# A change to a kernel

A Trainium2 kernel in raw Bass. Each change is traced through the code before it is run; then its result is given, and at the end why.

## The inputs

From the reference program:

~~~python
D_MODEL = 1024
BATCH = 1
SEQ = 256
DEPTH = 2
CHUNK = 64
Q_BLOCK = 128
ROPE_THETA = 10000.0
EPS = 1e-6
A_HEADS = 4
A_HEAD_DIM = 64
A_V_DIM = 2 * A_HEAD_DIM
B_HEADS = 8
B_KV_HEADS = 2
B_HEAD_DIM = 64
WINDOW = 128
WINDOW_CHUNKS = WINDOW // CHUNK
A_Q = A_HEADS * 2 * A_HEAD_DIM
A_K = A_HEADS * 2 * A_HEAD_DIM
A_V = A_HEADS * A_V_DIM
B_Q = B_HEADS * B_HEAD_DIM
B_K = B_KV_HEADS * B_HEAD_DIM
B_V = B_KV_HEADS * B_HEAD_DIM
L0_IN = A_Q + A_K + A_V + B_Q + B_K + B_V
L0_OUT = A_V + B_Q
L0_SPLIT = (A_Q, A_Q + A_K, A_Q + A_K + A_V, A_Q + A_K + A_V + B_Q,
            A_Q + A_K + A_V + B_Q + B_K)
C_HEADS = 16
C_Q_RANK = 256
C_KV_RANK = 128
C_NOPE = 64
C_ROPE = 32
C_V = 64
C_QK = C_NOPE + C_ROPE
C_IN = C_Q_RANK + C_KV_RANK + C_ROPE
C_OUT = C_HEADS * C_V
D_FF = 2816
N_EXPERTS = 8
TOP_K = 2
D_FF_EXPERT = 3584
kernel_name = "hybrid_diff_swa_mla_moe_trunk"
_drawn_inputs = setup_inputs
def setup_inputs(seed: int = 0) -> dict:
    key = jax.random.key(seed)
    ks = jax.random.split(key, 32)
    def w(k, shape, fan_in):
        return jax.random.normal(k, shape, jnp.float32) * fan_in ** -0.5
    def gain(k, n):
        return 1.0 + 0.05 * jax.random.normal(k, (n,), jnp.float32)
    return {
        "x": jax.random.normal(ks[0], (BATCH, SEQ, D_MODEL), jnp.float32),
        "l0_norm_attn": gain(ks[1], D_MODEL),
        "l0_w_in": w(ks[2], (D_MODEL, L0_IN), D_MODEL),
        "l0_a_q_norm": gain(ks[3], A_HEAD_DIM),
        "l0_a_k_norm": gain(ks[4], A_HEAD_DIM),
        "l0_a_lambda": 0.1 * jax.random.normal(ks[5], (4, A_HEAD_DIM), jnp.float32),
        "l0_a_subln": gain(ks[6], A_V_DIM),
        "l0_b_q_norm": gain(ks[7], B_HEAD_DIM),
        "l0_b_k_norm": gain(ks[8], B_HEAD_DIM),
        "l0_b_sinks": 0.5 * jax.random.normal(ks[9], (B_HEADS,), jnp.float32),
        "l0_w_out": w(ks[10], (L0_OUT, D_MODEL), L0_OUT),
        "l0_norm_ffn": gain(ks[11], D_MODEL),
        "l0_ffn_w_gu": w(ks[12], (D_MODEL, 2 * D_FF), D_MODEL),
        "l0_ffn_w_down": w(ks[13], (D_FF, D_MODEL), D_FF),
        "l1_norm_attn": gain(ks[14], D_MODEL),
        "l1_c_w_in": w(ks[15], (D_MODEL, C_IN), D_MODEL),
        "l1_c_q_lora_norm": gain(ks[16], C_Q_RANK),
        "l1_c_kv_lora_norm": gain(ks[17], C_KV_RANK),
        "l1_c_w_uq": w(ks[18], (C_Q_RANK, C_HEADS * C_QK), C_Q_RANK),
        "l1_c_w_ukv": w(ks[19], (C_KV_RANK, C_HEADS * (C_NOPE + C_V)), C_KV_RANK),
        "l1_c_q_norm": gain(ks[20], C_QK),
        "l1_c_k_norm": gain(ks[21], C_QK),
        "l1_c_w_out": w(ks[22], (C_OUT, D_MODEL), C_OUT),
        "l1_norm_ffn": gain(ks[23], D_MODEL),
        "l1_router": w(ks[24], (D_MODEL, N_EXPERTS), D_MODEL),
        "l1_exp_w_gu": w(ks[25], (N_EXPERTS, D_MODEL, 2 * D_FF_EXPERT), D_MODEL),
        "l1_exp_w_down": w(ks[26], (N_EXPERTS, D_FF_EXPERT, D_MODEL), D_FF_EXPERT),
    }
def setup_inputs(seed=0):
    import zlib
    import numpy as np
    out = dict(_drawn_inputs(seed))
    spreads = {}
    factors = {'l0_b_q_norm': 4.691,
     'l0_b_k_norm': 4.711,
     'l0_b_sinks': 8.0,
     'l1_c_q_lora_norm': 3.955,
     'l1_c_kv_lora_norm': 3.08,
     'l1_c_q_norm': 8.0,
     'l1_c_k_norm': 4.146}
    for name, (base, spread) in spreads.items():
        noise = np.random.default_rng([zlib.crc32(name.encode()), seed]).standard_normal(out[name].shape)
        drawn = base * np.exp(spread * noise) if base else spread * noise
        out[name] = __import__('jax').numpy.asarray(drawn.astype(out[name].dtype))
    for name, factor in factors.items():
        out[name] = (out[name] * factor).astype(out[name].dtype)
    return out
~~~

## The kernel

This version passes the check below. Parts that the changes do not touch are left out, as marked.

~~~python
import math
import numpy as np
import concourse.bass as bass
from concourse import mybir
from contextlib import ExitStack
P = 128
D = 1024
SEQ = 256
NT = SEQ // P
KC = D // P
CHUNK = 64
EPS = 1e-6
# ... lines 13 to 18 left out
C_HEADS, C_NOPE, C_ROPE, C_V = 16, 64, 32, 64
# ... lines 20 to 23 left out
NE, FFE = 8, 3584
LAM_INIT = 0.8 - 0.6 * math.exp(-0.3 * 0)
NEG = -1.0e30
COLS = 512
# ... lines 28 to 54 left out
        for kind in ("ffn_g", "ffn_u"):
# ... lines 56 to 63 left out
GROUP = 32
# ... lines 65 to 79 left out
NG = 3
# ... lines 81 to 94 left out
GATHERS = {0: (0, 1)} | {i0: (i0, i1) for i0, i1 in GATHER_AT.values()}
# ... lines 96 to 105 left out
    return max(i0 for i0 in GATHERS if i0 <= i)
# ... lines 107 to 120 left out
    return sum(TRANSFERS[k % NU] for k in range(last % HOMES, last + 1, HOMES))
def loop_transfers(n):
# ... lines 123 to 129 stand in the diff
SLAB = 16512
HI_AHEAD = (3, 4, 6)
LO_AHEAD = (5, 6)
U0 = len(STREAM)
SLAB_HOMES = 15
RING_FIRST = 2
HOME_OF = [14] + [(U0 - RING + i) % RING for i in range(RING_FIRST)]
HOME_OF += range(SLAB_HOMES, SLAB_HOMES + LATE_HOMES)
HOME_OF += [(U0 - RING + i) % RING for i in range(RING_FIRST, RING)]
# ... lines 139 to 147 left out
X_NORM0, X_MERGE0, X_NORM1 = 0, 4, 8
# ... lines 149 to 151 left out
X_MERGE1 = X_LORA + 2
X_NORM3 = X_MERGE1 + 4
# ... lines 154 to 164 stand in the diff
    if c1 - c0 == 1:
        m = n // 2 if n == PIECE else n
# ... lines 167 to 172 left out
R_NORM0, R_QK0, R_SUB, R_NORM1, R_NORM2, R_LORA, R_KQ1, R_NORM3 = 0, 2, 10, 12, 14, 16, 18, 22
R_COLS = [1, 1] + [n for n in IN0_HEADS for _ in range(NT)] + [4, 4, 1, 1, 1, 1, 2, 2, 16, 16, 16, 16, 1, 1]
R_OFF = [sum(R_COLS[:i]) for i in range(len(R_COLS))]
def build(nc, A):
    f32, f32r, i32 = mybir.dt.float32, mybir.dt.float32r, mybir.dt.int32
    ALU, ACT, AX = mybir.AluOpType, mybir.ActivationFunctionType, mybir.AxisListType
    ctx = ExitStack()
    with ctx:
        def sb(name, shape, dt=f32):
            return ctx.enter_context(nc.sbuf_tensor(name, shape, dt))
        def sem(name):
            return ctx.enter_context(nc.semaphore(name))
# ... lines 185 to 193 left out
        hT_hi = placed("hT_hi", [P, KC, SEQ], f32r, 12)
        hT_lo = placed("hT_lo", [P, KC, SEQ], f32r, 13)
# ... lines 196 to 198 left out
        stat = sb("stat", [P, sum(R_COLS)])
# ... lines 200 to 208 left out
        rw_gained = sb("rw_gained", [P, KC, GROUP])
        gains = sb("gains", [P, N_GAINS])
# ... lines 211 to 228 left out
        triu = arena1[:, 0:P]
        iota = arena1[:, P:2 * P]
        ones = arena1[:, 2 * P:3 * P]
        tie = arena1[:, 384:448].rearrange("p (e f) -> p e f", e=NE)
# ... lines 233 to 236 left out
        rt = arena1[:, 512:1024]
# ... lines 238 to 245 left out
        x_cols = arena3[:, 0:KC * SEQ].rearrange("p (c n) -> p c n", c=KC)
        logits_T = arena3[:, 2048:2048 + SEQ]
        idle = arena2[:, 0:COLS]
# ... lines 249 to 259 left out
        gate = arena3[:, 0:1536].rearrange("p (g n) -> p g n", g=NG)
# ... lines 261 to 279 left out
        PS = ctx.enter_context(nc.psum_tensor("PS", [P, 8, COLS], f32))
        def bank(b):
            return PS[:, b, :]
# ... lines 283 to 301 left out
        rstd_ready = sem("rstd_ready")
        ffn_scaled = sem("ffn_scaled")
        padded = sem("router_padded")
        x_copied = sem("x_copied")
        x_copied_odd = sem("x_copied_odd")
# ... lines 307 to 309 left out
        x_updated = sem("x_updated")
        transposed = sem("transposed")
        hi_split = sem("hi_split")
        lo_split = sem("lo_split")
# ... lines 314 to 328 left out
        probs_summed = sem("probs_summed")
# ... lines 330 to 339 left out
        routed = sem("routed")
        router_step = sem("router_step")
        logit_exp = sem("logit_exp")
# ... lines 343 to 368 left out
        def bc(ap, axis, n):
            shape = list(ap.shape)
            return ap.unsqueeze(axis).broadcast_to(shape[:axis] + [n] + shape[axis:])
        @block.sync
        def _(sp):
# ... lines 374 to 438 left out
        def _(pool):
            steps = [0]
            def link(ins):
                steps[0] += 1
                ins.then_inc(pool_step, 1)
                pool.wait_ge(pool_step, steps[0])
# ... lines 445 to 496 left out
            half = C_ROPE // 2
# ... lines 498 to 511 left out
            pool.dma_start(triu, A["triu"]).then_inc(moe_loaded, 16)
            pool.dma_start(iota, A["iota"]).then_inc(moe_loaded, 16)
            pool.dma_start(arena1[:, 384:448], A["tie"]).then_inc(moe_loaded, 16)
# ... lines 515 to 524 left out
        def _(a):
            steps = [0]
            def link(ins):
                steps[0] += 1
                ins.then_inc(act_step, 1)
                a.wait_ge(act_step, steps[0])
# ... lines 531 to 552 left out
            def split_bank(i, dst, src):
                a.wait_ge(transposed, i + 1)
# ... lines 555 to 560 stand in the diff
            def attention(s0, kind, ahead, i0):
                def exps(i):
                    t, j = i // 4, i % 4
                    nk = P * (t + 1)
                    a.wait_ge(bias_ready, s0 // 2 + i + 1)
                    if i >= 2:
                        a.wait_ge(probs_transposed, s0 + 2 * i - 2)
                        if kind == "C":
                            a.wait_ge(probs_summed, i - 1)
                    sm = small[:, i % 2, :]
                    if kind == "AB" and j >= 2:
                        a.activation(sm[:, 16:20], sm[:, 12:16], ACT.Exp)
                    for s in range(2):
                        for m in range(2):
                            o, c = 2 * m + s, 4 * j + 2 * s + m
                            ins = a.activation(probs[:, i % 2, s, m, 0:nk],
                                               bank(6 * (i % 2) + m)[:, s * SEQ:s * SEQ + nk], ACT.Exp,
                                               bias=sm[:, 4 + o:5 + o], scale=q_scale[:, 0, t, c:c + 1],
                                               accum_out=sm[:, 8 + o:9 + o] if kind == "AB" else None)
                        ins.then_inc(exp_done, 1)
                def copy_probs(j):
                    t, p = j // 8, j % 8
                    nb = (t + 1) * (1 if kind == "AB" and p < 4 else 2)
                    a.wait_ge(probs_transposed, s0 + j + 1)
                    if j >= 2:
                        a.wait_ge(pv_done, s0 + j - 1)
                    a.activation(probsT[:, j % 2, 0:nb, :],
                                 bank(2 + j % 2)[:, 0:nb * P].rearrange("p (b n) -> p b n", b=nb),
                                 ACT.Copy).then_inc(probsT_ready, 1)
# ... lines 590 to 598 left out
                for j in range(8):
# ... lines 600 to 605 left out
                    if j == 4:
                        split_half(i0, 0, 0, 5)
                    if j == 5:
                        split_half(i0 + 1, 0, 1, 1)
                split_half(i0 + 2, 1, 0, 4)
# ... lines 611 to 623 stand in the diff
                norm_square(R_NORM0, t, h[:, t, :])
            def evacuate(dst, b, scale):
                a.activation(dst, b, ACT.Copy, scale=scale).then_inc(evacuated, 1)
            for i, (_, n, c0, c1, w) in enumerate(IN0):
                def task():
                    q = IN0_ORDER.index(n)
                    for t in range(NT):
                        if q == 0:
                            a.wait_ge(rstd_ready, R_NORM0 + t + 1)
# ... lines 633 to 645 left out
                    if q == 1:
                        a.wait_ge(lam_exp, 1)
                        a.activation(lam[:, 2:4], lam[:, 0:2], ACT.Exp).then_inc(lam_exp, 1)
# ... lines 649 to 653 left out
            def copy_heads(i, dst, b):
                a.wait_ge(qk_transposed, i + 1)
                a.activation(dst, b, ACT.Copy).then_inc(qkT_ready, 1)
# ... lines 657 to 670 left out
            for t in range(NT):
                a.wait_ge(x_updated, 3 + t)
# ... lines 673 to 706 left out
            for t in range(NT):
# ... lines 708 to 718 left out
                for c0, c1, acc in ((0, C_QR, stat[:, o:o + 1]), (C_QR, C_QR + C_KVR, stat[:, o + 1:o + 2]),
                                    (C_QR + C_KVR, C_IN, k_rope[:, t, 64:65])):
                    ins = a.activation(hflat[:, C_IN * t + c0:C_IN * t + c1], z1[:, t, c0:c1], ACT.Square,
                                       accum_out=acc)
                ins.then_inc(squared, 1)
                split_ahead(first(IN1) + t)
            for t in range(NT):
# ... lines 726 to 732 left out
                for n in range(4):
                    src = bank(4 * t + n).rearrange("p (s n) -> p s n", n=C_NOPE + C_V)
                    a.activation(kb[:, 4 * n:4 * n + 4, 0:C_NOPE], src[:, :, 0:C_NOPE], ACT.Copy,
                                 scale=stat[:, o + 1:o + 2]).then_inc(k_ready, 1)
# ... lines 737 to 743 left out
            def query_copies(t):
# ... lines 745 to 750 left out
                for n in range(3):
                    a.activation(q1[t][:, n * COLS:(n + 1) * COLS], bank(4 * t + n), ACT.Copy,
                                 scale=stat[:, o:o + 1]).then_inc(q_evac, 1)
# ... lines 754 to 758 left out
            def last_values():
                vb = v1[:, 1, :].rearrange("p (s n) -> p s n", n=C_V)
                o = R_OFF[R_LORA + 1]
                for n in range(4):
                    src = bank(4 + n).rearrange("p (s n) -> p s n", n=C_NOPE + C_V)
                    ins = a.activation(vb[:, 4 * n:4 * n + 4, :], src[:, :, C_NOPE:], ACT.Copy,
                                       scale=stat[:, o + 1:o + 2])
# ... lines 766 to 785 left out
            for g in range(2):
                a.wait_ge(transposed, X_NORM3 + 2 * g + 1)
                a.activation(x_cols[:, 4 * g:4 * g + 4, 0:P], bank(g).rearrange("p (c n) -> p c n", c=4), ACT.Copy)\
                    .then_inc(x_copied, 1)
                a.wait_ge(x_updated, 11 + g)
                norm_square(R_NORM3, g, h[:, g, :])
            for t in range(NT):
                o = R_OFF[R_NORM3 + t]
# ... lines 794 to 800 stand in the diff
                per_bank = KC // len(banks)
                xT = tokens_in[:, 0:KC * n].rearrange("p (c n) -> p c n", c=KC)
                for q, b in enumerate(banks):
                    a.wait_ge(gathered, gathered_through(i0) - len(banks) + q + 1)
                    for j in range(per_bank):
                        c = per_bank * q + j
                        a.activation(xT[:, c, :], bank(b)[:, j * n:(j + 1) * n], ACT.Copy,
                                     scale=gains[:, G_MOE + c:G_MOE + c + 1]).then_inc(xT_ready, 1)
            def copy_tokens_loop(p, i, e=None):
                xT = tokens_in[:, 0:KC * CAP].rearrange("p (c n) -> p c n", c=KC)
                for b in range(2):
                    a.wait_ge(gathered, per(gathered_through(NE) + 2 * (NE * (p - 1) + i) + b + 1, e, 2))
                    for j in range(4):
                        c = 4 * b + j
                        a.activation(xT[:, c, :], bank(b)[:, j * CAP:(j + 1) * CAP], ACT.Copy,
                                     scale=gains[:, G_MOE + c:G_MOE + c + 1]).then_inc(xT_ready, 1)
            def copy_scatters():
                a.wait_ge(scat_transposed, 1)
                a.activation(scat_first, bank(3).rearrange("p (b n) -> p b n", n=256), ACT.Copy).then_inc(scat_ready, 1)
# ... lines 820 to 825 left out
                a.activation(scat_blocks[4][0:96, :], bank(5)[0:96, 0:256], ACT.Copy).then_inc(scat_ready, 1)
# ... lines 827 to 836 left out
            def expert(p, i, e, ng, last):
# ... lines 838 to 845 left out
                for k in range(SETS):
# ... lines 847 to 852 left out
                    if k == 0 and p:
                        a.wait_ge(scattered, per(scatters_before(p, i) + 4, e, 4))
                        a.wait_ge(scat_ready, 4 * p + 4)
                        a.activation(scatT[0:CAP, :], scatT_all[0:CAP, bass.ds(e, 1) if not isinstance(e, int) else
                                                                slice(e, e + 1), :]
                                     .rearrange("p e n -> p (e n)"), ACT.Copy).then_inc(scatT_ready, 1)
                for g in range(ng):
                    set_done(SETS, g, EXP.index(("gu", SETS, KC // 2 - 1)))
                    a.activation(gate[0:64, g, :], PS[64:P, GU_BANKS[SETS][g], :], ACT.Copy).then_inc(odd_copied, 1)
# ... lines 862 to 869 left out
                for g in range(ng):
# ... lines 871 to 874 left out
                    a.activation(gate[64:P, g, :], PS[64:P, 3 + g, :], ACT.Copy).then_inc(y_odd, 1)
# ... lines 876 to 888 left out
        def _(v):
            steps = [0]
            def link(ins):
                steps[0] += 1
                ins.then_inc(dve_step, 1)
                v.wait_ge(dve_step, steps[0])
# ... lines 895 to 918 left out
            def split_bank(i, dst, hi, src):
                v.wait_ge(hi_split, i + 1)
                v.tensor_tensor(dst, src, hi.bitcast(f32), ALU.subtract).then_inc(lo_split, 1)
# ... lines 922 to 927 stand in the diff
            def norm_mean(r, nsq, t):
                v.wait_ge(squared, nsq + t + 1)
                mean_square(r + t, 1.0 / D)
            def rotate(zt, nh, width, lead, half, cos, sin):
# ... lines 932 to 943 left out
            def attention(s0, kind, ahead, i0):
                def front(i):
# ... lines 946 to 950 left out
                    scale = q_scale[:, 1, t, 4 * j:4 * j + 4].rearrange("p (s m) -> p m s", s=2)
# ... lines 952 to 963 left out
                    else:
                        link(ins)
                        link(v.tensor_reduce(fields[:, 0], sc[:, :, :, 0:nk], AX.X, ALU.max))
                        v.tensor_tensor(fields[:, 1], fields[:, 0], scale, ALU.mult).then_inc(bias_ready, 1)
                def sink_of(k, j):
                    return sinks[:, k, :].rearrange("p (m s) -> p m s", m=2)[:, :, 2 * j - 4:2 * j - 2]
                def back(i):
                    t, j = i // 4, i % 4
                    nk = P * (t + 1)
                    sm = small[:, i % 2, :]
                    fields = sm.rearrange("p (f m s) -> p f m s", m=2, s=2)
                    v.wait_ge(exp_done, s0 + 2 * i + 2)
                    if kind == "C":
                        v.tensor_reduce(fields[:, 2], probs[:, i % 2, :, :, 0:nk].rearrange("p s m n -> p m s n"),
                                        AX.X, ALU.add).then_inc(probs_summed, 1)
                        v.wait_ge(probs_summed, i + 1)
                        link(v.reciprocal(rinv[:, t, 4 * j:4 * j + 4].rearrange("p (s m) -> p m s", s=2), fields[:, 2]))
                    elif j >= 2:
                        link(v.tensor_tensor(fields[:, 2], fields[:, 2], fields[:, 4], ALU.add))
                        link(v.reciprocal(rinv[:, t, 0:8].rearrange("p (m s) -> p m s", m=2)[:, :, 2 * j - 4:2 * j - 2],
                                          fields[:, 2]))
                    else:
                        link(v.reciprocal(sm[:, 24:28], sm[:, 8:12]))
                        v.tensor_scalar(sm[:, 28:30], sm[:, 26:28], lam[:, 4:5], None, ALU.mult)
# ... lines 988 to 991 left out
                        for s in range(2):
                            p0, p1 = probs[:, i % 2, s, 0, 0:nk], probs[:, i % 2, s, 1, 0:nk]
                            v.scalar_tensor_tensor(out=p0, in0=p1, scalar=sm[:, 28 + s:29 + s], in1=p0,
                                                   op0=ALU.mult, op1=ALU.add).then_inc(probs_ready, 1)
# ... lines 996 to 998 left out
                def final(t, g):
# ... lines 1000 to 1004 left out
                    elif kind == "AB":
                        o = R_OFF[R_SUB + t]
                        v.wait_ge(rstd_ready, R_SUB + t + 1)
# ... lines 1008 to 1035 left out
            def add_residual(t, n, b):
                xs = x[:, t, n * COLS:(n + 1) * COLS]
                v.tensor_tensor(xs, xs, b, ALU.add).then_inc(x_updated, 1)
            def residual(pieces, k, between):
# ... lines 1040 to 1044 left out
                between()
                v.wait_ge(first_tile, k)
                add_residual(0, 1, bank(1))
# ... lines 1048 to 1059 stand in the diff
                norm_mean(R_NORM0, 0, t)
            tables = (2, 3, 0, 1)
            def early_values():
# ... lines 1063 to 1077 left out
            for i, (_, n, c0, c1, w) in enumerate(IN0):
                def task():
# ... lines 1080 to 1092 left out
                    for t in range(NT):
# ... lines 1094 to 1096 left out
                        v.wait_ge(rstd_ready, r + 1)
# ... lines 1098 to 1202 left out
            half = C_ROPE // 2
# ... lines 1204 to 1210 left out
            def key_heads(t):
# ... lines 1212 to 1214 left out
                v.wait_ge(rstd_ready, r + 1)
# ... lines 1216 to 1240 left out
            def query_scales(t):
                v.wait_ge(rstd_ready, R_KQ1 + NT + t + 1)
                query_scale(t, 0, R_KQ1 + NT + t, C_HEADS, C_QK ** -0.5)
            for t in range(NT):
                v.wait_ge(rstd_ready, R_LORA + t + 1)
# ... lines 1246 to 1262 left out
            def copy_half(g):
                v.wait_ge(transposed, X_NORM3 + 2 * g + 2)
                v.tensor_copy(x_cols[:, 4 * g:4 * g + 4, P:2 * P], bank(2 + g).rearrange("p (c n) -> p c n", c=4))\
                    .then_inc(x_copied_odd, 1)
# ... lines 1267 to 1269 left out
            L = rt[:, 32:48]
            Lt = L.rearrange("p (t e) -> p t e", t=NT)
            norm_mean(R_NORM3, 20, 1)
            v.wait_ge(routed, 1)
            v.tensor_copy(logits_T, bank(4)[:, 0:SEQ]).then_inc(logits_out, 1)
# ... lines 1275 to 1321 stand in the diff
                for t in range(NT):
                    s = (slice(None), t, slice(SLOT0[i0], SLOT0[i1]))
                    v.tensor_tensor(packed_gated[s].rearrange("p (e s) -> p e s", s=n),
                                    packed[s].rearrange("p (e s) -> p e s", s=n),
                                    bc(sorted_gates[:, 8 * t + i0:8 * t + i1], 2, n), ALU.mult)\
                        .then_inc(onehot_ready, 1)
            def mark_slots_loop(p):
                for t in range(NT):
                    v.tensor_tensor(onehot[:, t, :, :], bc(iota[:, 0:CAP], 1, NE),
                                    bc(sorted_slot[:, 8 * t:8 * t + NE], 2, CAP), ALU.is_equal)\
                        .then_inc(onehot_ready, 1)
                v.wait_ge(onehot_ready, 2 * MARKS + 4 * (p - 1) + 2)
                for t in range(NT):
                    v.tensor_tensor(onehot_gated[:, t, :, :], onehot[:, t, 0:NE, :],
# ... lines 1336 to 1343 stand in the diff
            more = rt[:, 64:64 + M * M].rearrange("p (e f) -> p e f", e=M)
            same = rt[:, 256:256 + M * M].rearrange("p (e f) -> p e f", e=M)
            my_count, other_count = bc(cnt[:, 1:NE], 2, M), bc(cnt[:, 1:NE], 1, M)
            link(v.tensor_tensor(more, other_count, my_count, ALU.is_gt))
            link(v.tensor_tensor(same, other_count, my_count, ALU.is_equal))
# ... lines 1349 to 1360 left out
            pick(over[:, 1:NE], cnt[:, 1:NE])
            link(v.tensor_tensor(over, over, caps, ALU.subtract))
# ... lines 1363 to 1374 stand in the diff
            def silu_first(k, g):
                for j in range(2):
                    c = slice(256 * j, 256 * (j + 1))
                    ins = v.scalar_tensor_tensor(out=act_exp[64 * j:64 * (j + 1), g, :], in0=gate[0:64, g, c], scalar=1.0,
                                                 in1=PS[0:64, GU_BANKS[k][g], c], op0=ALU.add, op1=ALU.mult)
                ins.then_inc(half_silu, 1)
            def silu_second(k, g):
                for j in range(2):
                    half, c = act_exp[64 * j:64 * (j + 1), g, :], slice(256 * j, 256 * (j + 1))
# ... lines 1384 to 1386 left out
            def expert(p, i, e, ng):
# ... lines 1388 to 1431 left out
                for n in range(2):
                    for g in range(ng):
                        if n == 0:
                            v.wait_ge(y_odd, per(gb + g + 1, e, NG))
# ... lines 1436 to 1442 stand in the diff
                    add_scattered(scatters_before(p + 1, 0) - 4 + q, LAST_BANKS[q])
            for i in range(NE):
                expert(0, i, None, GROUPS_AT[i])
            add_last(0)
            most = v.value_load(nmax_i[0:1, 0:1], min_val=0, max_val=SEQ)
            with v.If(most > 0):
                for p in range(1, PASSES):
                    v.wait_ge(stored, 64 * p)
                    v.memset(y_exp, 0.0).then_inc(y_ready, 1)
                    if p == 1:
                        v.tensor_tensor(sorted_te, sorted_te, bc(caps, 1, NT), ALU.subtract).then_inc(router_step, 1)
                    else:
                        v.tensor_scalar(sorted_slot, sorted_slot, -float(CAP), None, ALU.add).then_inc(router_step, 1)
                    v.wait_ge(router_step, p + 1)
# ... lines 1457 to 1462 left out
        def _(pe):
# ... lines 1464 to 1466 left out
                return pe.matmul(out, xl, wh, start=False, stop=stop)
            def keep_clock(b, n):
# ... lines 1469 to 1477 stand in the diff
                    ins = pe.transpose(bank(b)[:, c * P:(c + 1) * P], src[:, t, cc * P:(cc + 1) * P], ident[:, :])
                ins.then_inc(transposed, 1)
# ... lines 1480 to 1499 left out
            def attention(s0, kind, pieces, i0, between=None):
# ... lines 1501 to 1533 left out
                def values(i):
# ... lines 1535 to 1538 left out
                    if i == 12:
                        pe.wait_ge(lo_split, i0 + 1)
# ... lines 1541 to 1560 left out
                    between()
                scores(1)
# ... lines 1563 to 1570 stand in the diff
                    transposes(2 * i + 1)
                    if i == 5:
# ... lines 1573 to 1586 left out
                pe.wait_ge(lo_split, i0 + 2)
                chunk_products(u0 + 1, 0, bank(0), 4, 8).then_inc(early_out, 1)
            pe.wait_ge(idle_set, 1)
            idle_clock(7, 3)
            pe.wait_ge(ident_loaded, 16)
            for g in range(2):
                for t in range(NT):
# ... lines 1594 to 1599 stand in the diff
                k = 2 * IN0_ORDER.index(n) + t
                if k < NT:
                    pe.wait_ge(lo_split, X_NORM0 + t + 1 + (2 if c0 >= KC // 2 else 0))
# ... lines 1603 to 1619 left out
            def first_halves(updated, banks):
                for t in range(NT):
                    pe.wait_ge(x_updated, updated + t)
                    transpose_half(x, t, 0, banks[t])
            def rest_of_out(pieces, i0, updated, banks):
                u0 = first(pieces)
                for i in range(2):
                    pe.wait_ge(lo_split, i0 + 3 + i)
# ... lines 1628 to 1635 left out
            def second_half1(t):
                pe.wait_ge(x_updated, 3 + t)
                pe.wait_ge(lo_split, X_NORM1 + t + 1)
# ... lines 1639 to 1644 left out
            for i, (name, k, c0, c1, w) in enumerate(FFN):
                u = f0 + i
                s = u % SLOTS
                for t in range(NT):
                    if i == 0:
                        second_half1(t)
                        pe.wait_ge(lo_split, X_NORM1 + t + 1)
                    elif i == 1:
                        pe.wait_ge(lo_split, X_NORM1 + NT + t + 1)
                    if name in ("ffn_g", "ffn_u"):
# ... lines 1655 to 1658 left out
                        if name == "ffn_u" and c0 == 0 and k >= 1:
                            pe.wait_ge(lo_split, X_FFN + 2 * k + t - 1)
# ... lines 1661 to 1693 left out
            pe.wait_ge(lo_split, X_NORM2 + 1)
            piece_products(u, 0, bank(4)[:, 0:C_IN])
            for g in range(2):
                pe.wait_ge(x_updated, 7 + g)
                transpose_half(x, 1, g, 2 + g)
            pe.wait_ge(lo_split, X_NORM2 + 2)
            piece_products(u + 1, 0, bank(4)[:, 0:C_IN]).then_inc(first_tile, 1)
            pe.wait_ge(lo_split, X_NORM2 + 3)
# ... lines 1702 to 1708 left out
            pe.wait_ge(lo_split, X_NORM2 + 4)
            piece_products(u + 1, 1, bank(5)[:, 0:C_IN]).then_inc(used, 1)
            u = first(UKV)
            for t in range(NT):
                if t:
                    pe.wait_ge(lo_split, X_LORA + NT)
                else:
                    pe.wait_ge(lo_split, X_LORA + 1)
# ... lines 1717 to 1750 left out
            pe.wait_ge(qkT_ready, 7)
            pe.wait_ge(qkT_copied, 5)
# ... lines 1753 to 1785 stand in the diff
            pe.matmul(bank(6)[:, 8:16], ones, sel[:, 0:8], start=True, stop=False)
            pe.matmul(bank(6)[:, 8:16], triu, sel[:, 8:16], start=False, stop=True).then_inc(counted, 1)
            pe.matmul(bank(7)[:, 0:8], ones, sel[:, 0:8], start=True, stop=False)
            pe.matmul(bank(7)[:, 0:8], ones, sel[:, 8:16], start=False, stop=True).then_inc(counted, 1)
            def gather(i0):
                pe.wait_ge(h_ready, NT)
                i0, i1 = GATHERS[i0]
# ... lines 1793 to 1813 left out
            def scatter(weights, y, n, banks, halves=(0, 1)):
                for half in halves:
                    for t in range(NT):
                        pe.matmul(bank(banks[2 * half + t]), weights[t][0:n, :],
                                  y[0:n, half * COLS:(half + 1) * COLS], start=True, stop=True).then_inc(scattered, 1)
# ... lines 1819 to 1840 left out
            def expert(p, i, e, ng, last):
# ... lines 1842 to 1845 left out
                else:
                    i0, i1 = GATHERS[gather_of(i)]
                    width, o = SLOT0[i1] - SLOT0[i0], SLOT0[i] - SLOT0[i0]
                xT = tokens_in[:, 0:KC * width].rearrange("p (c n) -> p c n", c=KC)
                for n, (kind, k, c) in enumerate(EXP):
# ... lines 1851 to 1913 left out
                    if kind == "d" and k == SETS - 1 and c == CHUNKS_DN - 2:
                        if p == 0 and i in GATHER_AT:
                            pe.wait_ge(act_ready, ab + ng * (SETS + 1))
                            pe.wait_ge(onehot_ready, MARKS)
                            gather(i + 1)
# ... lines 1919 to 1925 stand in the diff
                expert(0, i, None, GROUPS_AT[i], i == NE - 1)
            for half in range(2):
                pe.wait_ge(y_ready, 2 * groups_before(1, 0) - (0 if half else GROUPS_AT[-1]))
                scatter_block(5, LAST_BANKS, (half,))
# ... lines 1930 to 1963 left out
def shape_tables():
# ... lines 1965 to 1968 left out
    i = np.arange(P)
    e = np.arange(NE)
    tie = np.broadcast_to((e[None, :] < e[:, None]).reshape(1, NE * NE), (P, NE * NE))
    fold = np.arange(P)[:, None] % GROUP == e[None, :]
# ... lines 1973 to 1979 stand in the diff
    tiles = np.empty((NE, NU, P, PIECE), np.float32)
    halves = gu.reshape(NE, KC, P, 2, FFE)
    for n, (kind, k, c) in enumerate(EXP):
        if kind == "d":
# ... lines 1984 to 2015 left out
~~~

## The check

Each version is built for the chip and then run in the instruction-level simulator with its race detector on. The run must end, and the outputs must be finite and agree with the reference within bounds. A version can fail by a data race, a semaphore race, a deadlock, NaN or inf, wrong values, a read of memory that it has not written, or a refusal by the build. The simulator fills memory that was never written with NaN and refuses most reads of bytes that still belong to an earlier tile. The race detector takes semaphore waits and drains, with what follows from them, as order. Queue order serves between TensorE's matmuls and transposes, except in the row-tile case below; on another engine it does not order a compute instruction's write after an earlier compute instruction's read, whatever the distance. It also counts as data races, when nothing orders them, two engines on one PSUM bank and 32-partition quadrant, reads included; two matmuls from different row tiles of one tiling mode into one bank and quadrant; and two Pool instructions in which different Q7 cores both read or both write the same 16 partitions, the cores being counted from each operand's start partition. A wait on an engine's compute instruction covers its earlier compute instructions. Most reads of SBUF or PSUM bytes last written under another tensor's name are refused, padding included.

## Change 1, to the kernel above

~~~diff
--- before.py
+++ after.py
@@ -123,7 +123,7 @@
     every = sum(TRANSFERS[n % LOOP_HOMES::LOOP_HOMES])
     return every, sum(TRANSFERS[n % LOOP_HOMES:n + 1:LOOP_HOMES])
 STREAM = IN0 + OUT0 + FFN + IN1 + UKV + UQ + OUT1
-FILL = (3, 3, 3, 3, 1)
+FILL = {"AB": (9, 3, 3, 3, 7), "C": (3, 3, 3, 3, 1)}
 SCAT_BANKS = (3, 4, 5, 7)
 ADD_BANKS = (3, 4, 5, 7)
 LAST_BANKS = (0, 1, 2, 6)
@@ -154,11 +154,13 @@
 X_ACT = NT * FFN_CHUNKS
 MAIN_LANDED = [sum(TRANSFERS[k % NU] for k in range(h, NE * NU, HOMES)) for h in range(HOMES)]
 F_OUT0, F_UP, F_FFN, F_IN1, F_UKV, F_UQ, F_OUT1 = 1, 2, 3, 6, 7, 8, 9
-GAIN_AT = {"w_in0": 0, "ffn_g": KC, "ffn_u": KC, "w_in1": 2 * KC, "w_uq": 4 * KC, "w_ukv": 4 * KC + 2}
+GAIN_AT = {"ffn_g": KC, "ffn_u": KC, "w_in1": 2 * KC, "w_uq": 4 * KC, "w_ukv": 4 * KC + 2}
 G_MOE, N_GAINS = 3 * KC, 4 * KC + 3
 def piece_halves(u):
     name, _, c0, c1, w = STREAM[u]
     n = piece_floats(STREAM[u])
+    if name not in GAIN_AT and n == COLS:
+        return (((0, n, None),),)
     if name not in GAIN_AT:
         return ((0, n // 2, None),), ((n // 2, n, None),)
     g = GAIN_AT[name] + c0
@@ -555,6 +557,12 @@
                 a.activation(dst, src, ACT.Copy).then_inc(hi_split, 1)
             def split_half(i, t, g, b):
                 split_bank(i, hT_hi[:, 4 * g:4 * g + 4, t * P:(t + 1) * P], bank(b).rearrange("p (c n) -> p c n", c=4))
+            def gained_half(t, g, b):
+                a.wait_ge(transposed, X_NORM0 + 2 * g + t + 1)
+                for c in range(4 * g, 4 * g + 4):
+                    ins = a.activation(hT_hi[:, c, t * P:(t + 1) * P], bank(b)[:, (c % 4) * P:(c % 4 + 1) * P], ACT.Copy,
+                                       scale=gains[:, c:c + 1])
+                ins.then_inc(hi_split, 1)
             def norm_square(r, t, out):
                 a.activation(out, x[:, t, :], ACT.Square,
                              accum_out=stat[:, R_OFF[r + t]:R_OFF[r + t] + 1]).then_inc(squared, 1)
@@ -611,13 +619,13 @@
                 split_half(i0 + 3, 1, 1, 5)
             a.dma_start(ident[:, :], A["ident"]).then_inc(ident_loaded, 16)
             a.dma_start(gains[:, :], A["gains"]).then_inc(gains_loaded, 16)
-            split_half(X_NORM0, 0, 0, 0)
-            split_half(X_NORM0 + 1, 1, 0, 2)
             a.wait_ge(gains_loaded, 16)
+            gained_half(0, 0, 0)
+            gained_half(1, 0, 2)
             for u in range(3):
                 split_piece(u, piece_floats(STREAM[u]))
-            split_half(X_NORM0 + 2, 0, 1, 1)
-            split_half(X_NORM0 + 3, 1, 1, 3)
+            gained_half(0, 1, 1)
+            gained_half(1, 1, 3)
             split_ahead(0)
             split_ahead(1)
             for t in range(NT):
@@ -794,7 +802,10 @@
                 a.wait_ge(rstd_ready, R_NORM3 + t + 1)
                 a.activation(h[:, t, :], x[:, t, :], ACT.Copy, scale=stat[:, o:o + 1]).then_inc(h_ready, 1)
             a.wait_ge(router_step, 1)
-            a.activation(rt[:, 0:16], rt[:, 16:32], ACT.Exp).then_inc(logit_exp, 1)
+            for t in range(NT):
+                o = R_OFF[R_NORM3 + t]
+                a.activation(rt[:, NE * t:NE * (t + 1)], rt[:, 16 + NE * t:16 + NE * (t + 1)], ACT.Exp,
+                             scale=stat[:, o:o + 1]).then_inc(logit_exp, 1)
             def copy_tokens(i0):
                 i0, i1 = GATHERS[i0]
                 n, banks = SLOT0[i1] - SLOT0[i0], gather_banks(i0, i1)
@@ -922,6 +933,14 @@
             def split_half(i, t, g, b):
                 s = (slice(None), slice(4 * g, 4 * g + 4), slice(t * P, (t + 1) * P))
                 split_bank(i, hT_lo[s], hT_hi[s], bank(b).rearrange("p (c n) -> p c n", c=4))
+            def gained_half(t, g, b):
+                v.wait_ge(hi_split, X_NORM0 + 2 * g + t + 1)
+                for c in range(4 * g, 4 * g + 4):
+                    s = (slice(None), c, slice(t * P, (t + 1) * P))
+                    ins = v.scalar_tensor_tensor(out=hT_lo[s], in0=bank(b)[:, (c % 4) * P:(c % 4 + 1) * P],
+                                                 scalar=gains[:, c:c + 1], in1=hT_hi[s].bitcast(f32),
+                                                 op0=ALU.mult, op1=ALU.subtract)
+                ins.then_inc(lo_split, 1)
             def mean_square(r, inv, cols=None):
                 s = stat[:, R_OFF[r]:R_OFF[r] + R_COLS[r]]
                 v.tensor_scalar(s, s, inv, EPS, ALU.mult, ALU.add).then_inc(ms_ready, 1)
@@ -1048,12 +1067,12 @@
                 v.wait_ge(used, u0 + len(pieces))
                 add_residual(1, 1, bank(7))
             v.memset(idle, 0.0).then_inc(idle_set, 1)
-            split_half(X_NORM0, 0, 0, 0)
-            split_half(X_NORM0 + 1, 1, 0, 2)
+            gained_half(0, 0, 0)
+            gained_half(1, 0, 2)
             for u in range(3):
                 split_piece(u, piece_floats(STREAM[u]))
-            split_half(X_NORM0 + 2, 0, 1, 1)
-            split_half(X_NORM0 + 3, 1, 1, 3)
+            gained_half(0, 1, 1)
+            gained_half(1, 1, 3)
             split_ahead(0)
             split_ahead(1)
             for t in range(NT):
@@ -1275,47 +1294,37 @@
             v.wait_ge(moe_loaded, 64)
             v.wait_ge(tabs_built, 3)
             v.wait_ge(folded, 1)
-            v.wait_ge(rstd_ready, R_NORM3 + NT)
-            o = R_OFF[R_NORM3]
-            link(v.tensor_tensor(Lt, bank(5)[:, 0:NT * NE].rearrange("p (t e) -> p t e", t=NT),
-                                 bc(stat[:, o:o + NT], 2, NE), ALU.mult))
-            link(v.tensor_reduce(rt[:, 48:50], Lt, AX.X, ALU.max))
-            v.tensor_tensor(rt[:, 16:32].rearrange("p (t e) -> p t e", t=NT), Lt, bc(rt[:, 48:50], 2, NE),
-                            ALU.subtract).then_inc(router_step, 1)
+            link(v.tensor_copy(Lt, bank(5)[:, 0:NT * NE].rearrange("p (t e) -> p t e", t=NT)))
             gt = rt[:, 64:192].rearrange("p (t e f) -> p t e f", t=NT, e=NE)
             eq = rt[:, 256:384].rearrange("p (t e f) -> p t e f", t=NT, e=NE)
             sel = rt[:, 192:208]
             gates = rt[:, 208:224]
             mine, others = bc(Lt, 3, NE), bc(Lt, 2, NE)
+            link(v.tensor_tensor(eq, others, mine, ALU.is_equal))
             link(v.tensor_tensor(gt, others, mine, ALU.is_gt))
-            link(v.tensor_tensor(eq, others, mine, ALU.is_equal))
             link(v.tensor_tensor(eq, eq, bc(tie, 1, NT), ALU.mult))
             link(v.tensor_tensor(gt, gt, eq, ALU.add))
             link(v.tensor_reduce(sel.rearrange("p (t e) -> p t e", t=NT), gt, AX.X, ALU.add))
             v.tensor_scalar(sel, sel, 1.5, None, ALU.is_lt).then_inc(ranks_ready, 1)
+            link(v.tensor_reduce(rt[:, 48:50], Lt, AX.X, ALU.max))
+            v.tensor_tensor(rt[:, 16:32].rearrange("p (t e) -> p t e", t=NT), Lt, bc(rt[:, 48:50], 2, NE),
+                            ALU.subtract).then_inc(router_step, 1)
+            slot = rt[:, 224:240]
             v.wait_ge(ranks_ready, 1)
-            v.wait_ge(logit_exp, 1)
-            gates3 = gates.rearrange("p (t e) -> p t e", t=NT)
-            link(v.tensor_tensor(gates, rt[:, 0:16], sel, ALU.mult))
-            link(v.tensor_reduce(rt[:, 52:54], gates3, AX.X, ALU.add))
-            link(v.reciprocal(rt[:, 54:56], rt[:, 52:54]))
-            link(v.tensor_tensor(gates3, gates3, bc(rt[:, 54:56], 2, NE), ALU.mult))
-            slot = rt[:, 224:240]
             v.wait_ge(counted, 1)
             link(v.scalar_tensor_tensor(out=slot, in0=bank(6)[:, 0:16], scalar=1.0, in1=sel, op0=ALU.add, op1=ALU.mult))
-            link(v.tensor_scalar(slot, slot, -1.0, None, ALU.add))
             def add_scattered(n, b, e=None):
                 v.wait_ge(scattered, per(n + 1, e, 4))
                 xs = x[:, n % 2, n % 4 // 2 * COLS:(n % 4 // 2 + 1) * COLS]
                 v.tensor_tensor(xs, xs, bank(b), ALU.add).then_inc(scat_added, 1)
             sorted_slot, sorted_gates = rt[:, 440:456], rt[:, 456:472]
             ranks, cnt, over, ids = rt[:, 472:479], rt[:, 480:488], rt[:, 488:496], rt[:, 496:504]
-            def mark_slots(i0, i1):
+            def mark_slots(i0, i1, slots):
                 n = GROUP * GROUPS_AT[i0]
                 for t in range(NT):
                     v.tensor_tensor(packed[:, t, SLOT0[i0]:SLOT0[i1]].rearrange("p (e s) -> p e s", s=n),
                                     bc(iota[:, 0:n], 1, i1 - i0),
-                                    bc(sorted_slot[:, 8 * t + i0:8 * t + i1], 2, n), ALU.is_equal)\
+                                    bc(slots[:, 8 * t + i0:8 * t + i1], 2, n), ALU.is_equal)\
                         .then_inc(onehot_ready, 1)
             def gate_slots(i0, i1):
                 n = GROUP * GROUPS_AT[i0]
@@ -1336,8 +1345,8 @@
                                     bc(sorted_gates[:, 8 * t:8 * t + 8], 2, CAP), ALU.mult).then_inc(onehot_ready, 1)
             slot_te = slot.rearrange("p (t e) -> p t e", t=NT)
             sorted_te = sorted_slot.rearrange("p (t e) -> p t e", t=NT)
+            mark_slots(0, 1, slot)
             link(v.tensor_copy(sorted_te[:, :, 0:1], slot_te[:, :, 0:1]))
-            mark_slots(0, 1)
             v.wait_ge(counted, 2)
             link(v.tensor_copy(cnt, bank(7)[:, 0:8]))
             M = NE - 1
@@ -1363,12 +1372,18 @@
             link(v.tensor_reduce(nmax[0:1, :], over[0:1, :], AX.X, ALU.max))
             link(v.tensor_scalar(nmax[0:1, :], nmax[0:1, :], 0.0, None, ALU.max))
             v.tensor_copy(nmax_i[0:1, :], nmax[0:1, :]).then_inc(flag_ready, 1)
+            v.wait_ge(logit_exp, NT)
+            gates3 = gates.rearrange("p (t e) -> p t e", t=NT)
+            link(v.tensor_tensor(gates, rt[:, 0:16], sel, ALU.mult))
+            link(v.tensor_reduce(rt[:, 52:54], gates3, AX.X, ALU.add))
+            link(v.reciprocal(rt[:, 54:56], rt[:, 52:54]))
+            link(v.tensor_tensor(gates3, gates3, bc(rt[:, 54:56], 2, NE), ALU.mult))
             link(v.tensor_copy(sorted_gates.rearrange("p (t e) -> p t e", t=NT)[:, :, 0:1], gates3[:, :, 0:1]))
             for t in range(NT):
                 pick(sorted_slot[:, 8 * t + 1:8 * t + NE], slot[:, 8 * t + 1:8 * t + NE])
                 pick(sorted_gates[:, 8 * t + 1:8 * t + NE], gates[:, 8 * t + 1:8 * t + NE])
             for run in RUNS[1:]:
-                mark_slots(*run)
+                mark_slots(*run, sorted_slot)
             v.wait_ge(onehot_ready, MARKS)
             for run in RUNS:
                 gate_slots(*run)
@@ -1436,7 +1451,7 @@
                         b, o = (0, GROUP * g) if p else block_of(SLOT0[i] + GROUP * g)
                         r = GROUP * n
                         v.tensor_tensor(y_blocks[b % 2][o:o + GROUP, n * COLS:(n + 1) * COLS],
-                                        gate[64 + r:64 + r + GROUP, g, :], PS[r:r + GROUP, 3 + g, :], ALU.add)\
+                                        PS[64 + r:64 + r + GROUP, 3 + g, :], PS[r:r + GROUP, 3 + g, :], ALU.add)\
                             .then_inc(y_ready, 1)
             def add_last(p):
                 for q in range(4):
@@ -1469,9 +1484,9 @@
                 for _ in range(n):
                     pe.matmul(bank(b), hT_hi[:, 0, 0:P], hT_hi[:, 0:2, :].rearrange("p c n -> p (c n)"),
                               start=True, stop=True)
-            def idle_clock(b, n):
+            def idle_clock(b, n, w=COLS):
                 for _ in range(n):
-                    pe.matmul(bank(b), idle[:, 0:P], idle, start=True, stop=True)
+                    pe.matmul(bank(b)[:, 0:w], idle[:, 0:P], idle[:, 0:w], start=True, stop=True)
             def transpose_half(src, t, g, b):
                 for c in range(4):
                     cc = 4 * g + c
@@ -1563,8 +1578,8 @@
                 if between is not None:
                     pe.wait_ge(qkT_ready, 17)
                 for i in range(8):
-                    if i < len(FILL):
-                        keep_clock(2, FILL[i])
+                    if i < len(FILL[kind]):
+                        keep_clock(2, FILL[kind][i])
                     if i + 2 < 8:
                         scores(i + 2)
                     transposes(2 * i)
@@ -1594,6 +1609,7 @@
                     if g == 0:
                         pe.wait_ge(x_loaded[t], 16)
                     transpose_half(x, t, g, 2 * t + g)
+            idle_clock(7, 3, SEQ)
             def bank0(n, t):
                 return bank((4 + 2 * IN0_ORDER.index(n) + t) % 8)
             def ready0(i, n, c0, t):
@@ -1753,33 +1769,41 @@
             transpose_heads1(q1[0], 0)
             pe.wait_ge(qkT_ready, 12)
             def last_heads():
+                keep_clock(6, 12)
                 pe.wait_ge(qk_normed, 8)
                 pe.wait_ge(qkT_ready, 13)
                 pe.wait_ge(qkT_copied, 7)
                 transpose_heads1(q1[1], 2)
             attention(16, "C", OUT1, X_MERGE1, last_heads)
             rest_of_out(OUT1, X_MERGE1, 9, (0, 2))
-            for t in range(NT):
-                pe.wait_ge(x_updated, 11 + t)
-                transpose_half(x, t, 1, 2 * t + 1)
+            def token_clock(b, n):
+                for _ in range(n):
+                    pe.matmul(bank(b)[:, 0:SEQ], x_cols[:, 0, 0:P], x_cols[:, 0, :], start=True, stop=True)
+            def logits(half):
+                for q in range(4):
+                    c = 4 * half + q
+                    ins = pe.matmul(PS[GROUP * q:GROUP * (q + 1), 4, 0:SEQ], rw_gained[:, c, :], x_cols[:, c, :],
+                                    start=half == 0, stop=half == 1)
+                return ins
+            pe.wait_ge(x_updated, 11)
+            transpose_half(x, 0, 1, 1)
+            pe.wait_ge(x_copied, 1)
+            pe.wait_ge(x_copied_odd, 1)
+            logits(0)
+            pe.wait_ge(x_updated, 12)
+            transpose_half(x, 1, 1, 3)
+            token_clock(7, 1)
             pe.wait_ge(x_copied, 2)
             pe.wait_ge(x_copied_odd, 2)
-            for j in range(2):
-                for q in range(4):
-                    c = 2 * q + j
-                    ins = pe.matmul(PS[GROUP * q:GROUP * (q + 1), 4, 0:SEQ], rw_gained[:, c, :], x_cols[:, c, :],
-                                    start=j == 0, stop=j == 1)
-            ins.then_inc(routed, 1)
+            logits(1).then_inc(routed, 1)
+            token_clock(7, 1)
             pe.wait_ge(logits_out, 1)
             pe.wait_ge(moe_loaded, 64)
             for t in range(NT):
                 ins = pe.matmul(bank(5)[:, t * NE:(t + 1) * NE], logits_T[:, t * P:(t + 1) * P], fold,
                                 start=True, stop=True)
             ins.then_inc(folded, 1)
-            def token_clock(n):
-                for _ in range(n):
-                    pe.matmul(bank(3)[:, 0:SEQ], x_cols[:, 0, 0:P], x_cols[:, 0, :], start=True, stop=True)
-            token_clock(6)
+            token_clock(7, 4)
             pe.wait_ge(ranks_ready, 1)
             sel = rt[:, 192:208]
             pe.matmul(bank(6)[:, 0:8], triu, sel[:, 0:8], start=True, stop=True)
@@ -1919,7 +1943,7 @@
                         elif p and not last:
                             pe.wait_ge(act_ready, per(ab + ng * (SETS + 1), e, 4 * NG))
                             gather_loop(e + 1)
-            token_clock(1)
+            token_clock(3, 2)
             pe.wait_ge(onehot_ready, 2)
             gather(0)
             for i in range(NE):
@@ -1973,7 +1997,7 @@
     order = np.concatenate([GROUP * np.array(GROUPS_AT), [-1], RANK_AT, [-1], e[1:]])
     return {
         "ident": np.eye(P), "rope": np.concatenate(rope(HD) + rope(C_ROPE), 1),
-        "triu": i[:, None] < i[None, :], "iota": np.broadcast_to(i[None, :], (P, P)), "tie": tie,
+        "triu": i[:, None] < i[None, :], "iota": np.broadcast_to(i[None, :] + 1, (P, P)), "tie": tie,
         "order": np.concatenate([np.broadcast_to(order, (P, 3 * NE)), fold], 1),
     }
 def expert_tiles(gu, down):
~~~

### Trace

1. The hunks in order.
- `FILL` becomes a dict by kind, with AB counts 9,3,3,3,7.
- `w_in0` leaves `GAIN_AT`, and `piece_halves` gets an `n == COLS` case.
- ACT `gained_half` writes `hT_hi`. Its calls follow the `gains_loaded` wait.
- ACT router exp is split per t, scaled by `stat`, with two `logit_exp` increments.
- DVE `gained_half` writes `hT_lo`, with matching calls.
- DVE router: raw logits in `Lt`, eq/gt swapped, max and subtract moved later, gates moved later, slot no longer decremented.
- `mark_slots` takes `slots`. Expert 0 is marked from `slot`.
- The DVE expert sum reads `PS[64 + r:...]` in place of `gate[64 + r:...]`.
- PE: `idle_clock` width, `FILL[kind]`, 3 idle matmuls in bank 7, `keep_clock(6, 12)`, logits in two halves in bank 4, `token_clock(b, n)` in banks 7 and 3.
- `iota` holds 1..128.

2. `FILL`. The loop tests `i < len(FILL[kind])`. Both tuples have length 5, so i=0..4 fill bank 2 as before, with other counts for AB only. These are back-to-back PE writes in the same bank, placed where fills already stood. The added repeats bring no new bank or reader; they only lengthen PE work.

3. Weight gain for IN0. Was the gain dropped or doubled? Formerly w_in0 pieces carried gain index 0 + c. Now `a.activation(hT_hi[:, c, ...], bank(b)..., scale=gains[:, c:c + 1])` applies column c to chunk c, and the weights take None. The product is unchanged. A single-chunk 512-float piece formerly gave one half through `m = n // 2 if n == PIECE else n`. The new `n == COLS` case gives one half again. The consumers of the halves are left out.

4. `gained_half` ordering. ACT waits `transposed` at X_NORM0+2g+t+1: calls (0,0,0), (1,0,2), (0,1,1), (1,1,3) wait for 1, 2, 3, 4. PE transposes with g outer and t inner into bank 2t+g: banks 0, 2, 1, 3. They match. One `hi_split` follows four activations, and its wait covers the earlier ones. DVE waits hi_split 1..4, then computes `in0*gains - hi` with one PSUM operand. DVE has no own `gains_loaded` wait, but ACT waited for 16 before its activations and DVE waits for those. That closes the gains read. `lo_split` gets one increment per call, as before.

5. `idle_clock(7, 3, SEQ)` writes bank 7 columns 0:256 from `idle`, set before `idle_set`. Bank 7 was already used by `idle_clock(7, 3)`, and the transposes use banks 0..3. Later bank-7 products come from the same engine. Closed.

6. `keep_clock(6, 12)` in `last_heads` writes bank 6 before the `qk_normed` 8 wait. Earlier readers include `last_values`, reading bank 4+n for n=2, and the query copies of t=1, reading bank 4+2. Whether PE has already waited on those depends on waits in lines left out, so this stays open. `hT_hi` is read here, and the next writes to it are the splits inside attention, which need transposes that PE issues later.

7. Logits. `logits(0)` takes c=0..3 with start=True in quadrants 0..3 of bank 4. `logits(1)` takes c=4..7 with stop=True. Each quadrant q gets q and q+4 where it formerly got 2q and 2q+1. `fold` adds all four quadrants, so the total over eight c is unchanged. Is a group cleared in between? The intervening PE writes go to banks 3 and 7, and has_written clearing covers one bank and its written quadrants only. The Trainium skill's PSUM page states that region. Closed.

8. x_cols reads. `logits(0)` needs chunks 0..3 for both tiles: `x_copied` 1 gives columns 0:P, `x_copied_odd` 1 gives P:2P. `transpose_half(x, 0, 1, 1)` follows x_updated 11, after `add_residual(0, 1, bank(1))`. `token_clock(7, 1)` follows x_updated 12, which is `add_residual(1, 1, bank(7))`. Its four sibling calls and the second count to `counted` are all PE work in one bank, and the matmul into bank 7 columns 0:8 restarts with start=True. Transposed numbering stays t0g0, t1g0, t0g1, t1g1, matching ACT's +1,+3 and DVE's +2,+4. Closed.

9. `token_clock(3, 2)` before gather 0 writes bank 3 after `x_copied_odd` 2, the reader of bank 3. It reads `x_cols`, which shares arena3 with `gate`. Gate is first written from expert results that PE produces afterwards. Closed.

10. Router maths. `Lt` is unscaled. rstd is positive and per token, so rank order is unchanged. max is taken on raw logits, and ACT computes exp(rstd·(L−max)) per t. ACT has already waited `rstd_ready` R_NORM3+t+1 in the h loop. The old DVE rstd wait served only the removed multiplication. Two increments meet `v.wait_ge(logit_exp, NT)` with NT=2. `router_step` 1 is still the single first increment, so p=1 waits for 2.

11. Router order on DVE. eq and gt are each linked, as are mult and add. `sel` is waited through `ranks_ready`. `gates` is computed after the wait for exp and linked before `pick`. `rt[:, 48:50]` is linked before the subtraction. Scratch in 1349 to 1360 is left out; the printed ranges 64:113 and 256:305 miss 0:32 and 192:240.

12. Slots. slot = (count+1)·sel, so selected tokens hold 1.. and others 0. iota 1..128 never equals 0. In later passes caps are subtracted, unselected values become negative, and iota still starts at 1. `cnt - caps` does not use iota. `mark_slots(0, 1, slot)` reads linked slot data, and the `onehot_ready` counts are unchanged. Closed.

13. The expert sum. The new line is
`PS[64 + r:64 + r + GROUP, 3 + g, :], PS[r:r + GROUP, 3 + g, :], ALU.add`.
For g=0: n=0 reads partitions 64:96 and 0:32 of bank 3; n=1 reads 96:128 and 32:64. For g=2 it is bank 5. Is the engine allowed this? DVE may read PSUM, but both in0 and in1 are PSUM tensors. The Trainium skill's PSUM page says a VectorE instruction takes at most one tensor input from PSUM; with two, the second is read as zeros and no error comes. The old code avoided this: ACT copied `gate[64:P, g, :]` from `PS[64:P, 3 + g, :]`. That copy and the `y_odd` wait remain, so ACT's read is ordered with DVE's; only the use of the copy is gone.

14. Effect. `y_blocks` is meant to be the sum of the two partition halves of the down projection. With in1 as zeros, only the 64+ half is kept, for every expert, group and n. The scatter then adds roughly half of each expert's sum into x. Data stay finite, since both halves were written. The error is on the order of the MoE output itself, far above rounding.

15. Could that line also race? DVE now reads quadrants 2 and 3 of bank 3+g after `y_odd`. The waits PE does before overwriting are in lines left out, so this is not decided.

16. Weighing. Everything up to the slots closes except bank 6 in step 6, which is possible but unseen. Step 13 is met on every schedule and for every expert. The stated behaviour is silent zeros, which gives finite wrong values; a refusal of the two-PSUM operand is the next likeliest form. The forecast is wrong values from the expert sum.

Verdict before the run: it gives wrong values (chance of passing: 12 in 100).

### Result

The version was refused by the build.

~~~text
AssertionError: tensor_tensor: in0 and in1 cannot both be in PSUM; an instruction reads at most one non-scalar input from PSUM (copy one to SBUF first)
  line 2037, in kernel: build(nc, A)
  line 899, in build: @block.vector
  line 1460, in _: expert(0, i, None, GROUPS_AT[i])
  line 1453, in expert: v.tensor_tensor(y_blocks[b % 2][o:o + GROUP, n * COLS:(n + 1) * COLS],
~~~

## Trying a fix

Step 13 found this fault; only its guess of silent zeros missed, for the build asserts first. The `tensor_tensor` at line 1453, reached from `expert(0, i, None, GROUPS_AT[i])` at line 1460, takes `in0` and `in1` both from `PS`. The sum needs the SBUF copy in `gate` back.

~~~diff
--- before.py
+++ after.py
@@ -1452,5 +1452,5 @@
                         r = GROUP * n
                         v.tensor_tensor(y_blocks[b % 2][o:o + GROUP, n * COLS:(n + 1) * COLS],
-                                        PS[64 + r:64 + r + GROUP, 3 + g, :], PS[r:r + GROUP, 3 + g, :], ALU.add)\
+                                        gate[64 + r:64 + r + GROUP, g, :], PS[r:r + GROUP, 3 + g, :], ALU.add)\
                             .then_inc(y_ready, 1)
             def add_last(p):
~~~

With `gate` as first input the sum reads PSUM once, and the kept `a.activation(gate[64:P, g, :], ...)` with the `y_odd` wait supplies and orders it. No count or space changes. The other printed Vector operations of the change have at most one PSUM input. The remaining risk is a fault the refusal hid, chiefly `keep_clock(6, 12)` against earlier readers of bank 6, whose waits are left out. A pass is much the likelier outcome. Chance of passing: 88 in 100.

The patched version passed the check.

The run confirms the cause: with `gate` back as `in0` the build goes through and the version passes, although it was not run on a chip. The patch cures the fault. It gives up only the direct PSUM read of the change and adds no wait, since the copy and `y_odd` had stayed. The pass also shows that `keep_clock(6, 12)`, named as a risk over left-out waits, is no fault under this check. Step 13 itself only gave the rule and what the chip does with a second PSUM input; the forecast that missed was step 16's.

## Why change 1 failed

A Vector instruction may take at most one tensor input from PSUM. The builder asserts this for `tensor_tensor`, and the Trainium skill's PSUM page states the same limit. Before the change the Scalar engine's copy of `PS[64:P, 3 + g, :]` into `gate[64:P, g, :]` kept one input in SBUF, and the `y_odd` wait ordered it.

The trace in hindsight. Step 13 found the line and the rule. Step 16 went wrong: it ranked "silent zeros, which gives finite wrong values" above a refusal. It took the skill's account of how silicon treats a second PSUM input as the way this check would fail, without asking whether the build comes first. It also says that everything up to the slots closes except bank 6, although steps 3 and 11 name left-out lines that they had not seen. Each version is built before it is simulated, and the memory of both operands can be read from the printed line, so an illegal pair is something a builder can reject outright. That no error comes is said of the hardware, not of the builder.

Step 8 miscounts: the diff prints three `token_clock` calls into bank 7, so the first has two siblings there, not four. The remaining call, `token_clock(3, 2)`, writes bank 3. The step's conclusion does not depend on the count.

The refused build never reached step 6's open question on bank 6 or step 15's on a race. The patched version keeps `keep_clock(6, 12)` and passed, so step 6 is not a fault there; step 15's new PSUM read is gone.

To carry over. When a change replaces an SBUF copy by a direct PSUM read in a Vector instruction with two tensor inputs, check where the other input lives, since at most one may be in PSUM; pointer scalars do not count. For `tensor_tensor` the build refuses two, so forecast the refusal before any wrong value.
